# A change to a kernel

A Trainium2 kernel in Tile. Each change is traced through the code before it is run; then its result is given, and at the end why.

## The inputs

From the reference program:

~~~python
D_MODEL = 1024
BATCH = 1
SEQ = 1024
DEPTH = 1
CTX_LEN = 256
GRID_W = 64
RET_HEADS = 4
RET_DK = 64
RET_DV = 128
RET_CHUNK = 128
MLA_HEADS = 4
MLA_NOPE = 128
MLA_ROPE = 64
MLA_V = 128
Q_LORA = 384
KV_LORA = 256
D_MIX = RET_HEADS * RET_DV + MLA_HEADS * MLA_V
D_FF = 4 * D_MODEL
ROPE_BASE = 10000.0
Q_BLOCK = 128
EPS = 1e-6
IN_SPLITS = (RET_HEADS * RET_DK, RET_HEADS * RET_DK, RET_HEADS * RET_DV, RET_HEADS * RET_DV,
             Q_LORA, KV_LORA, MLA_ROPE)
IN_COLS = sum(IN_SPLITS)
SPLIT_POINTS = tuple(int(v) for v in np.cumsum(IN_SPLITS)[:-1])
DEPTH_2 = 2
MIX_WIDTH = D_MODEL
FOURIER_WIDTH = MIX_WIDTH // 2
ATTN_WIDTH = MIX_WIDTH - FOURIER_WIDTH
N_FOURIER_GROUPS = 4
FOURIER_GROUP_DIM = FOURIER_WIDTH // N_FOURIER_GROUPS
N_ATTN_HEADS = 4
HEAD_DIM = ATTN_WIDTH // (2 * N_ATTN_HEADS)
V_HEAD_DIM = 2 * HEAD_DIM
QK_WIDTH = N_ATTN_HEADS * 2 * HEAD_DIM
V_WIDTH = N_ATTN_HEADS * V_HEAD_DIM
ROT_DIM = HEAD_DIM // 4
ROPE_THETA = 500000.0
def setup_inputs(seed=0):
    out = dict(first_inputs(seed))
    for name, value in second_inputs(seed + 1).items():
        if name != "x":
            out[name + "_2"] = value
    return out
def setup_inputs(seed=0):
    import zlib
    import numpy as np
    out = dict(_drawn_inputs(seed))
    spreads = {}
    factors = {'g_attn': 3.582,
     'g_ret': 6.989,
     'g_q_lora': 8.0,
     'w_uq': 2.966,
     'g_kv_lora': 8.0,
     'norm_gain_2': 3.592,
     'q_norm_gain_2': 8.0,
     'k_norm_gain_2': 8.0,
     'lambda_q1_2': 8.0,
     'lambda_q2_2': 3.811,
     'lambda_k2_2': 8.0,
     'subln_gain_2': 6.164}
    for name, (base, spread) in spreads.items():
        noise = np.random.default_rng([zlib.crc32(name.encode()), seed]).standard_normal(out[name].shape)
        drawn = base * np.exp(spread * noise) if base else spread * noise
        out[name] = __import__('jax').numpy.asarray(drawn.astype(out[name].dtype))
    for name, factor in factors.items():
        out[name] = (out[name] * factor).astype(out[name].dtype)
    return out
~~~

## The kernel

This version passes the check below. Parts that the changes do not touch are left out, as marked.

~~~python
import math
from contextlib import ExitStack
import numpy as np
import concourse.bass as bass
import concourse.tile as tile
from concourse import mybir
F = mybir.dt.float32
R = mybir.dt.float32r
AF = mybir.ActivationFunctionType
ALU = mybir.AluOpType
AX = mybir.AxisListType
PSUM = bass.MemoryType.PSUM
DRAM = bass.MemoryType.DRAM
P = 128
D = 1024
SEQ = 1024
CTX = 256
NT = SEQ // P
NC = CTX // P
KD = D // P
FF = 4096
H = 4
EPS = 1e-6
META = 16
L2 = SEQ + META
# ... lines 26 to 31 stand in the diff
    c = {}
    c["ident"] = np.eye(P, dtype=f32)
    freq = (f32(10000.0) ** (-np.arange(16, dtype=f32) / f32(16))).astype(f32)
    row = np.repeat(np.arange(SEQ // 64, dtype=f32), 64)
    col = np.tile(np.arange(64, dtype=f32), SEQ // 64)
    ang = np.concatenate([row[:, None] * freq, col[:, None] * freq], axis=-1).astype(np.float64)
# ... lines 38 to 48 left out
    ang = (np.arange(L2, dtype=f32)[:, None] * inv[None, :]).astype(np.float64)
# ... lines 50 to 53 left out
    s = 0.5 / math.sqrt(L2 * P)
    c["chan"] = np.stack([np.cos(a) * s, np.sin(a) * s], axis=1).astype(f32)
    def ang(l, k):
        return 2 * np.pi * ((l[:, None] * k[None, :]) % L2) / L2
    ke, ko = np.arange(0, HALF + 1, 2), np.arange(1, HALF, 2)
# ... lines 59 to 64 left out
    ):
# ... lines 66 to 71 left out
        tabs.append(t)
# ... lines 73 to 78 left out
class Net:
    def __init__(self, ctx, tc, I, C, out, dbg=None, upto=99):
        self.tc, self.nc, self.I, self.C, self.out = tc, tc.nc, I, C, out
# ... lines 82 to 84 left out
        self.const = self.pool("const")
        self.ps0 = self.pool("ps0", space=PSUM)
        self.sps = ExitStack()
        self.ctx.push(self.sps)
        self.banks(s=4)
        self.dram = self.pool("dram", space=DRAM)
        self.sc1 = ExitStack()
        self.c1 = self.pool("c1", stack=self.sc1, side="right")
# ... lines 93 to 95 left out
        elif upto == 2:
            self.wl.close()
            self.wh.close()
    def pool(self, name, bufs=1, space=None, side=None, stack=None):
        kw = {}
        if space is not None:
            kw["space"] = space
        if space is not DRAM:
            kw["reuse_waits"] = "tile"
        if side:
            kw["side"] = side
        return (stack or self.ctx).enter_context(self.tc.tile_pool(name=name, bufs=bufs, **kw))
    def tile(self, pool, shape, dt=F, tag=None, bufs=None, name=None):
        self.n += 1
        name = f"{name or tag}_{self.n}"
        kw = {}
        if bufs:
            kw["bufs"] = bufs
        return pool.tile(shape, dt, name=name, tag=tag or name, **kw)
    def mark(self, name):
        pass
    def banks(self, **n):
        self.sps.close()
        self.nb = dict(n, j=2, t=2)
        self.ps = self.pool("ps", space=PSUM, stack=self.sps)
# ... lines 121 to 124 left out
        return self.tile(pool, list(shape), F, tag=tag, bufs=self.nb[tag])
    def soon(self):
        return self.tc.high_priority(SOON)
    def dump(self, name, ap, at=lambda d: d):
        if name in self.dbg:
            self.nc.sync.dma_start(at(self.dbg[name]), ap)
    def high(self, eng, dst, src):
        nc = self.nc
        if eng == "pool":
            nc.gpsimd.tensor_scalar(dst, src, 1.0, 1.0, ALU.mult, ALU.mult)
        elif eng == "act":
            nc.scalar.activation(dst, src, AF.Copy)
        else:
            nc.vector.tensor_copy(dst, src)
    def low(self, dst, src, hi, eng="dve"):
        e = self.nc.vector if eng == "dve" else self.nc.gpsimd
        e.tensor_tensor(dst, src, hi.bitcast(F), ALU.subtract)
    def split(self, hi, lo, src, eng="act"):
        self.high(eng, hi, src)
        self.low(lo, src, hi)
    def mm3(self, ps, lh, ll, rh, rl, start, stop):
        nc = self.nc
        nc.tensor.matmul(ps, lh, rh, start=start, stop=False)
        nc.tensor.matmul(ps, lh, rl, start=False, stop=False)
        nc.tensor.matmul(ps, ll, rh, start=False, stop=stop)
    def transpose(self, dst, src):
        n = src.shape[0]
        self.nc.tensor.transpose(dst, src, self.ident[:n, :n])
    def rstd(self, pool, ss, n, rows, k=1, tag="rstd", scale=None, bias=EPS):
        nc = self.nc
        m = self.tile(pool, [P, k], F, tag=tag + "m", bufs=4)
        r = self.tile(pool, [P, k], F, tag=tag + "r", bufs=4)
        nc.vector.tensor_scalar(m[:rows], ss, 1.0 / n, bias, ALU.mult, ALU.add)
        nc.gpsimd.tensor_tensor(r[:rows], m[:rows], self.mhalf[:rows, :k], ALU.pow)
        return r
    def norm_T(self, pool, xt, rows, cols, dst, tag="n", xh=None):
# ... lines 161 to 164 left out
        ss = self.tile(pool, [P, 1], F, tag=tag + "ss", bufs=4)
        nc.scalar.activation(junk[:rows], xt, AF.Square, accum_out=ss[:rows])
        r = self.rstd(pool, ss[:rows], D, rows, tag=tag)
        xh = xt if xh is None else xh
        nc.vector.tensor_scalar(xh[:rows], xt, r[:rows, 0:1], None, ALU.mult)
        a, sh = cols
        for g in range(2):
# ... lines 172 to 175 left out
            for k in range(4):
                kk = 4 * g + k
                if sh is None:
                    if kk % 2:
                        nc.scalar.activation(dst[:, kk, :], tp[:, k, :rows], AF.Copy, scale=a[:, kk:kk + 1])
                    else:
                        nc.vector.tensor_scalar(dst[:, kk, :], tp[:, k, :rows], a[:, kk:kk + 1], None, ALU.mult)
                elif kk % 2:
                    nc.scalar.activation(dst[:, kk, :], tp[:, k, :rows], AF.Identity, scale=a[:, kk:kk + 1], bias=sh[:, kk:kk + 1])
                else:
                    nc.vector.tensor_scalar(dst[:, kk, :], tp[:, k, :rows], a[:, kk:kk + 1], sh[:, kk:kk + 1], ALU.mult, ALU.add)
    def weights(self, pool, src, n, tag, bufs, raw="raw", rawbufs=4, heng="pool", mul=None, rawpool=None, leng="dve"):
        nc = self.nc
        w = self.tile(rawpool or pool, [P, n], F, tag=raw, bufs=rawbufs)
        wv = w
        if len(src.shape) == 3:
            wv = w.rearrange("p (a b) -> p a b", a=src.shape[1])
        nc.sync.dma_start(wv, src)
        if mul is not None:
            nc.gpsimd.tensor_tensor(w, w, mul, ALU.mult)
        h = self.tile(pool, [P, n], R, tag=tag + "H", bufs=bufs)
        l = self.tile(pool, [P, n], R, tag=tag + "L", bufs=bufs)
# ... lines 198 to 200 left out
    def first(self, upto):
        nc, I, C, const = self.nc, self.I, self.C, self.const
        self.mark("start")
        self.ident = self.tile(const, [P, P], F, name="ident")
        nc.sync.dma_start(self.ident, C["ident"])
        self.mhalf = self.tile(const, [P, 16], F, name="mhalf")
        nc.vector.memset(self.mhalf, -0.5)
        self.ones = self.tile(const, [P, P], F, name="ones")
# ... lines 209 to 260 left out
        nc, I = self.nc, self.I
# ... lines 262 to 292 left out
    def decays(self):
        nc, I, C, const = self.nc, self.I, self.C, self.c1
# ... lines 295 to 354 left out
    def mix_one(self, upto):
        nc, I, C, const = self.nc, self.I, self.C, self.c1
# ... lines 357 to 360 left out
        W = I["w_in"][0]
        yT = self.tile(self.dram, [KD, P, SEQ], F, name="yT")
        self.yT = yT
        tiles = [("c", i) for i in range(NC)] + [("x", i) for i in range(NT)]
        self.gates = self.tile(self.dram, [2, D], F, name="gates")
        self.mod_f = self.tile(self.const, [P, 16], F, name="mod_f")
        w1 = ExitStack()
        p1 = self.pool("p1", stack=w1)
        raw = {}
# ... lines 370 to 376 left out
        def load_h(key):
            who, i = key
            src = I["ctx"][0] if who == "c" else I["x"][0]
# ... lines 380 to 389 left out
        def project(h, ws, which, n):
            hh, hl = h
            ps = self.bank("s", (P, n))
            for k in range(KD):
                wh, wl = ws[k][which]
# ... lines 395 to 482 left out
        def ret_out(i, qT, qfT, th):
# ... lines 484 to 505 left out
            on = self.tile(pg2, [P, 4, P], F, tag="on", bufs=2)
# ... lines 507 to 565 left out
        def lora(ps, n, g, hi, lo, sl):
            junk = self.tile(p3, [P, 384], mybir.dt.bfloat16, tag="lj", bufs=2)
            ss = self.tile(p3, [P, 1], F, tag="lss", bufs=4)
# ... lines 569 to 610 left out
        for h in range(H):
            hq.append([self.tile(p2, [P, SEQ], R, name=f"q{x}{h}") for x in "HL"])
            hk.append([self.tile(p2, [P, CTX + SEQ], R, name=f"k{x}{h}") for x in "HL"])
# ... lines 614 to 674 left out
        wa = ExitStack()
        pa = self.pool("pa", stack=wa, side="right")
        NK = NC + NT
        LK = CTX + SEQ
        scale = 1.0 / math.sqrt(192)
        chunks = ((0, 512), (512, 1024), (1024, 1280))
        def scores(h, i):
            sl = slice(i * P, (i + 1) * P)
            sps = []
            mx = self.tile(pa, [P, 4], F, tag="mx", bufs=3)
# ... lines 685 to 698 left out
            sm = self.tile(pa, [P, 4], F, tag="sm", bufs=3)
# ... lines 700 to 715 left out
        def values(h, pr, pT):
# ... lines 717 to 724 left out
            yt = self.tile(pa, [P, 256], F, tag="yt", bufs=1)
            nc.scalar.activation(yt, op, AF.Copy)
            nc.scalar.dma_start(yT[4 + h, :, pr * 256:(pr + 1) * 256], yt)
            self.dump("ym", yt, lambda d: d[h, :, pr * 256:(pr + 1) * 256])
        steps = [(h, i) for h in range(H) for i in range(NT)]
        ps_ = {steps[0]: scores(*steps[0])}
        for n, (h, i) in enumerate(steps):
            if n + 1 < len(steps):
                ps_[steps[n + 1]] = scores(*steps[n + 1])
            if i % 2 == 0:
                pT = [[self.tile(pa, [P, m, 2, P], R, tag=f"pT{m}{x}", bufs=b) for x in "HL"] for m, b in ((4, 3), (4, 3), (2, 1))]
            more(0.55)
            turn(ps_.pop((h, i)), i % 2, pT)
            if i % 2:
                values(h, i // 2, pT)
        more(64)
        wa.close()
        R0.close()
        self.sc1.close()
        wv.close()
        w2.close()
# ... lines 746 to 748 left out
        xm_d = self.tile(self.dram, [SEQ, D], F, name="xm")
        wf = ExitStack()
        ph = self.pool("phf", stack=wf, side="right")
        hH = self.tile(ph, [P, KD, SEQ], R, name="hfH")
        hL = self.tile(ph, [P, KD, SEQ], R, name="hfL")
        wmf = ExitStack()
        pmf = self.pool("pmf", stack=wmf)
        gtf = self.tile(pmf, [P, D], F, name="gtf")
        wo = ExitStack()
        po = self.pool("po", stack=wo)
        wt = [[], []]
        for n in range(2):
            for k in range(KD):
                tag, b = ("woa", 4) if n == 0 and k < 4 else ("wo", 2 * KD - 4)
                wt[n].append(self.weights(po, I["w_out"][0][k * P:(k + 1) * P, n * 512:(n + 1) * 512], 512, tag, b, "raw", 3))
        gta = self.tile(po, [P, D], F, name="gta")
        nc.sync.dma_start(gta, self.gates[0].partition_broadcast(P))
        nc.sync.dma_start(gtf, self.gates[1].partition_broadcast(P))
        def y_load(i):
            sl = slice(i * P, (i + 1) * P)
            yr = self.tile(po, [P, KD, P], F, tag="yr", bufs=2)
            nc.scalar.dma_start(yr, yT[:, :, sl].rearrange("k p t -> p k t"))
            yh = self.tile(po, [P, KD, P], R, tag="yh", bufs=2)
            yl = self.tile(po, [P, KD, P], R, tag="yl", bufs=2)
            self.split(yh, yl, yr, "pool")
            xt = self.tile(po, [P, D], F, tag="xt", bufs=2)
            nc.scalar.dma_start(xt, I["x"][0][sl, :])
            return yh, yl, xt
        def y_post(i, xt):
# ... lines 778 to 780 left out
            xh = self.tile(po, [P, D], F, tag="xh", bufs=1)
            hr = self.tile(po, [P, KD, P], F, tag="hr", bufs=1)
            self.norm_T(po, xt, P, (self.mod_f[:, 8:16], self.mod_f[:, 0:8]), hr, tag="po", xh=xh)
            self.split(hH[:, :, sl], hL[:, :, sl], hr, "pool")
        pw1a = self.pool("pw1a", stack=wf, side="right")
        EARLY = 3
        def ff_first(c, k, pool, tag, n, rawpool, raws):
            return self.weights(pool, I["w_ff1"][0][k * P:(k + 1) * P, c * 512:(c + 1) * 512], 512, tag, n, "raw", raws, rawpool=rawpool)
        nxt = y_load(0)
        for i in range(NT):
            if i == NT // 2:
                w1_early = [ff_first(0, k, pw1a, "f1a", EARLY, po, 3) for k in range(EARLY)]
            yh, yl, xt = nxt
            for n in range(2):
# ... lines 795 to 798 left out
                tm = self.tile(po, [P, 512], F, tag="tm", bufs=2)
                nc.vector.tensor_tensor(tm, ps, gta[:, hs], ALU.mult)
                nc.gpsimd.tensor_tensor(xt[:, hs], xt[:, hs], tm, ALU.add)
# ... lines 802 to 804 left out
        wo.close()
        self.mark("ffn")
        wff = ExitStack()
        pacc = self.pool("pacc", stack=wff)
        wfw = ExitStack()
        pf = self.pool("pf", stack=wfw)
        wraw = ExitStack()
# ... lines 812 to 815 left out
        pw1 = self.pool("pw1", stack=wf, side="right")
        def ff_out(i, hid, w2t):
            hn, o = divmod(i, 4)
            ts = slice(o * P, (o + 1) * P)
            for n in range(2):
# ... lines 821 to 825 left out
                nc.vector.tensor_tensor(d, ps, d, ALU.add)
        def ff_chunk(cidx):
# ... lines 828 to 830 left out
            w2t = [[self.weights(pf, I["w_ff2"][0][f0 + f * P:f0 + (f + 1) * P, n * 512:(n + 1) * 512], 512, "f2", 2 * FB, "raw", 3, mul=gtf[:, n * 512:(n + 1) * 512], rawpool=praw) for f in range(FB)] for n in range(2)]
# ... lines 832 to 835 left out
            for n in range(2):
                ns = slice(n * 512, (n + 1) * 512)
                def part(f, ps, k0, k1):
                    fs = slice(f * P, (f + 1) * P)
                    for k in range(k0, k1):
                        self.mm3(ps, w1t[k][0][:, fs], w1t[k][1][:, fs], hH[:, k, ns], hL[:, k, ns], k == 0, k == KD - 1)
                ready = EARLY if cidx == 0 and n == 0 else 0
                banks = {}
                if ready:
                    for f in range(FB):
                        banks[f] = self.bank("s")
                        part(f, banks[f], 0, ready)
                for f in range(FB):
                    ps = banks[f] if ready else self.bank("s")
# ... lines 850 to 853 left out
                    a = self.tile(pf, [P, 512], R, tag="hidH", bufs=2 * FB)
                    b = self.tile(pf, [P, 512], R, tag="hidL", bufs=2 * FB)
                    self.split(a, b, r, "act")
# ... lines 857 to 863 left out
        wraw.close()
        wf.close()
        self.mark("tail")
        self.open_h(0)
        self.hres = self.tile(self.dram, [L2, D], F, name="hres")
        with ExitStack() as st:
            pe = self.pool("pe", stack=st, side="right")
            gfin = self.tile(pe, [P, D], F, name="gfin")
            nc.sync.dma_start(gfin, I["g_final"].partition_broadcast(P))
            def tail(i):
                xt = acc[i]
                junk = self.tile(pe, [P, D], mybir.dt.bfloat16, tag="junk", bufs=1)
                ss = self.tile(pe, [P, 1], F, tag="ss", bufs=3)
                nc.scalar.activation(junk, xt, AF.Square, accum_out=ss)
                r = self.rstd(pe, ss, D, P, tag="fin")
# ... lines 879 to 881 left out
            mt = self.tile(pe, [P, D], F, name="meta")
            nc.sync.dma_start(mt[:META], I["meta_tokens_2"])
            nc.sync.dma_start(self.hres[0:META, :], mt[:META])
            for i in range(NT):
# ... lines 886 to 888 left out
                if i == 0:
                    self.norm_h(pe, mt, NT, 0)
# ... lines 891 to 893 left out
        wfw.close()
        wff.close()
        wmf.close()
    def where(self, t):
        return (P, META + t * P) if t < NT else (META, 0)
    def open_h(self, li):
        self.wh = ExitStack()
        p = self.pool(f"h{li}", stack=self.wh, side=("right", "left")[li])
        self.hH = self.tile(p, [P, KD, L2], R, name="h2H")
        self.hL = self.tile(p, [P, KD, L2], R, name="h2L")
        self.ng = self.tile(p, [P, D], F, name="ng")
# ... lines 905 to 918 stand in the diff
        def src(raw):
            cols = W[k * P:(k + 1) * P, 512:2048].rearrange("p (s c) -> p s c", s=3)[:, :, h * P:(h + 1) * P]
# ... lines 921 to 927 stand in the diff
    def norm_h(self, pool, xt, t, li):
        n, c0 = self.where(t)
        nc = self.nc
        xh = self.tile(pool, [P, D], F, tag="nxh", bufs=2)
        ss = self.tile(pool, [P, 1], F, tag="nss", bufs=4)
        nc.scalar.activation(xh[:n], xt[:n], AF.Square, accum_out=ss[:n])
        r = self.rstd(pool, ss[:n], D, n, tag="nh")
        nc.vector.scalar_tensor_tensor(xh[:n], xt[:n], r[:n, 0:1], self.ng[:n], ALU.mult, ALU.mult)
        for g in range(2):
# ... lines 937 to 941 left out
            self.split(self.hH[:, ks, c0:c0 + n], self.hL[:, ks, c0:c0 + n], tp[:, :, :n])
    def second(self, upto):
        nc, I, C, const = self.nc, self.I, self.C, self.const
        self.rope2 = self.tile(const, [P, NT + 1, 2, 16], F, name="rope2")
        nc.sync.dma_start(self.rope2[:, 0:NT], C["rope2"][META:].rearrange("(t p) a d -> p t a d", p=P))
        nc.sync.dma_start(self.rope2[:META, NT], C["rope2"][:META])
        for li in range(2):
            self.layer(li)
    def layer(self, li):
        nc, I, C = self.nc, self.I, self.C
        W = I["w_in_2"][li]
        last = li == 1
        linit = 0.8 - 0.6 * math.exp(-0.3 * li)
# ... lines 955 to 969 stand in the diff
        l2 = self.tile(lw, [P, 2], F, name="l2")
        lv4 = lv.rearrange("p (a b) d -> p a b d", b=2)
        nc.vector.tensor_tensor(lv4[:, :, 0, :], lv4[:, :, 0, :], lv4[:, :, 1, :], ALU.mult)
        nc.vector.tensor_reduce(l2, lv4[:, :, 0, :], AX.X, ALU.add)
        nc.scalar.activation(l2, l2, AF.Exp)
        nc.vector.tensor_tensor(neglam, l2[:, 1:2], l2[:, 0:1], ALU.subtract)
        nc.vector.tensor_scalar(neglam, neglam, linit, None, ALU.subtract)
        gqk = self.tile(lw, [P, 2, 64], F, name="gqk")
# ... lines 978 to 996 stand in the diff
                w = st["w"]
                ps = self.bank("j", (P, 384))
                for k in range(KD):
                    self.mm3(ps[:n], hH[:, k, sl], hL[:, k, sl], w[k][0], w[k][1], k == 0, k == KD - 1)
                zr = self.tile(lw, [P, 384], F, tag="zr", bufs=2)
                nc.scalar.activation(zr[:n], ps[:n], AF.Copy)
                st[t] = zr
            def post(t):
                n, c0 = self.where(t)
                sl = slice(c0, c0 + n)
                zr = st.pop(t)
                vh = self.tile(pe, [P, P], R, tag=f"vh{e}", bufs=NT + 1)
                vl = self.tile(pe, [P, P], R, tag=f"vl{e}", bufs=NT + 1)
                self.split(vh[:n], vl[:n], zr[:n, 256:384], "pool")
                vs[t] = (vh, vl)
                z = self.tile(lw, [P, 4, 64], F, tag="z", bufs=3)
                zf = z.rearrange("p a b -> p (a b)")
                nc.scalar.activation(zf[:n], zr[:n, :256], AF.Square)
                ss = self.tile(lw, [P, 4], F, tag="zs", bufs=2)
                nc.vector.tensor_reduce(ss[:n], z[:n], AX.X, ALU.add)
                r = self.rstd(lw, ss[:n], 64, n, k=4, tag="qk")
# ... lines 1018 to 1021 left out
                ta = self.tile(lw, [P, 4, 16], F, tag="rta", bufs=1)
                tb = self.tile(lw, [P, 4, 16], F, tag="rtb", bufs=1)
# ... lines 1024 to 1026 left out
                nc.vector.tensor_tensor(z[:n, :, 0:16], ta[:n], tb[:n], ALU.add)
                zk = self.tile(lw, [P, 2, 2, 64], F, tag="zk", bufs=2)
# ... lines 1029 to 1031 left out
                st[t] = zk
            def stack(t):
                n, c0 = self.where(t)
                sl = slice(c0, c0 + n)
                zk = st.pop(t)
# ... lines 1037 to 1039 left out
                with self.soon():
                    nc.scalar.activation(kst[:, :, sl], tp[:, :, :n], AF.Copy)
                    nc.vector.tensor_tensor(kst[64:128, :, sl], tp[64:128, :, :n], kst[64:128, :, sl].bitcast(F), ALU.subtract)
            def unit(j):
                def f():
                    if j == 0:
                        load()
                    if j <= NT:
                        mm(j)
                    if 1 <= j <= NT + 1:
                        post(j - 1)
                    if j >= 2:
                        stack(j - 2)
# ... lines 1053 to 1073 stand in the diff
                        load()
                    w = st["w"]
                    kind, g = three[j]
                    js = slice(j * P, (j + 1) * P)
                    a, b = n0s[m]
# ... lines 1079 to 1107 stand in the diff
        def softmaxes(h, t, qh, ql):
# ... lines 1109 to 1117 stand in the diff
                    nc.tensor.matmul(ps[:n, :b - a], qh[:, c, :n], kst[:, c, a:b], start=True, stop=False)
                    nc.tensor.matmul(ps[:n, :b - a], ql[:, c, :n], kst[:, c, a:b], start=False, stop=True)
                    nc.vector.tensor_reduce(mx[:n, j:j + 1], ps[:n, :b - a], AX.X, ALU.max)
# ... lines 1121 to 1131 stand in the diff
            nc.vector.scalar_tensor_tensor(st[:n, 3:4], st[:n, 0:1], EPS, st[:n, 0:1], ALU.mult, ALU.mult)
            nc.vector.scalar_tensor_tensor(p[0][:n], p[1][:n], st[:n, 2:3], p[0][:n], ALU.mult, ALU.add)
            return p[0], st
        def turn(t, p, pT, q0):
            n, _ = self.where(t)
            for g in range(3):
# ... lines 1138 to 1143 left out
                with self.soon():
                    self.split(pT[g][0][:nk, :, q0:q0 + n], pT[g][1][:nk, :, q0:q0 + n], tp[:nk, :len(kt), :n])
        def values(h, grp, pT):
            vs = heads[h][1]
            wide = sum(self.where(t)[0] for t in grp)
            op = self.bank("j", (P, NQ))
            for kk in range(NT + 1):
                nk, _ = self.where(kk)
# ... lines 1152 to 1180 stand in the diff
                nc.sync.dma_start(ga[:, 2 * P:wide], g_d[4 + h, :, 0:META])
            tp = self.bank("t", (P, NQ))
            q0 = 0
            for t, (on, _, _) in zip(grp, ons):
                n, _ = self.where(t)
                self.transpose(tp[:, q0:q0 + n], on[:n])
                q0 += n
            with self.soon():
                nc.vector.scalar_tensor_tensor(ya[:, :wide], tp[:, :wide], sub, ga[:, :wide], ALU.mult, ALU.mult)
            nc.scalar.dma_start(y_d[4 + h, :, c0:c0 + 2 * P], ya[:, :2 * P])
            if len(grp) == 3:
                nc.scalar.dma_start(y_d[4 + h, :, 0:META], ya[:, 2 * P:wide])
        wd, w1 = ExitStack(), ExitStack()
        wt = [[], []]
# ... lines 1195 to 1202 stand in the diff
            rems = [self.tile(pd, [P, 4, 96], F, name=f"rem{j}") for j in range(2)]
            def tables():
                for r in rems:
                    nc.gpsimd.memset(r, 0.0)
                ch = self.tile(pd, [P, 2, P], F, name="chtab")
                nc.sync.dma_start(ch, C["chan"])
                wfr = self.tile(pd, [P, 4, P], F, name="wfr")
                nc.sync.dma_start(wfr, I["w_fourier_2"][li].rearrange("g c e -> c g e"))
                for j in range(2):
                    ps = self.bank("j")
                    nc.tensor.matmul(ps, ch[:, j, :], wfr.rearrange("p g e -> p (g e)"), start=True, stop=True)
                    nc.scalar.activation(ab[j], ps, AF.Copy)
# ... lines 1215 to 1221 stand in the diff
                    tl = None
                    if j < 2:
                        tl = self.tile(pd, [P, 262], R, name=f"tl{cl}{j}")
                        self.low(tl, raw, th, "pool")
                    else:
# ... lines 1227 to 1237 stand in the diff
                nc.gpsimd.tensor_tensor(um[:, 1:HALF], u[:, 1:HALF], u[:, L2 - 1:HALF:-1], ALU.subtract)
                tt(x[0][:, 0:QUART], up[:, 0:QUART], up[:, HALF:QUART:-1], ALU.add)
                nc.scalar.activation(x[0][:, QUART:QUART + 1], up[:, QUART:QUART + 1], AF.Copy)
                tt(x[1][:, 0:QUART - 1], um[:, 1:QUART], um[:, HALF - 1:QUART:-1], ALU.subtract)
                tt(x[2][:, 0:QUART], up[:, 0:QUART], up[:, HALF:QUART:-1], ALU.subtract)
                tt(x[3][:, 0:QUART - 1], um[:, 1:QUART], um[:, HALF - 1:QUART:-1], ALU.add)
                nc.scalar.activation(x[3][:, QUART - 1:QUART], um[:, QUART:QUART + 1], AF.Copy)
                rem = rems[g % 2]
                for cl in range(4):
                    k = widths[cl] - 2 * P
                    dst = rem[:, cl, :].rearrange("p (a b) -> p a b", a=3)[:, :, :k]
                    nc.gpsimd.tensor_scalar(dst, rep(x[cl][:, 2 * P:2 * P + k], 3, 1), 1.0, 1.0, ALU.mult, ALU.mult)
                return x, rem
            def mix(g, x, rem):
                out = []
                for j in range(3):
                    n = P if j < 2 else 96
                    ps = self.bank("j", (P, 4, P))
# ... lines 1256 to 1265 stand in the diff
                        nc.vector.tensor_tensor(a[64:96], ps[64:96], a[64:96].bitcast(F), ALU.subtract)
                    out.append((a, b))
                return out
# ... lines 1269 to 1279 stand in the diff
                    cl = 2 * par + z
                    ps = self.bank("j", (P, 262))[:, :nk]
                    tt = tabs[cl]
                    for j in range(2):
                        self.mm3(ps, mt[j][0][:, cl, :], mt[j][1][:, cl, :], tt[j][0][:, :nk], tt[j][1][:, :nk], j == 0, False)
                    nc.tensor.matmul(ps, mt[2][0][:96, cl, :], tt[2][0][:96, :nk], start=False, stop=True)
                    if z == 0:
                        nc.scalar.activation(es[:, :nk], ps, AF.Copy)
                if par == 0:
                    lo, hi, k0 = y[:, 0:HALF + 1:2], y[:, L2 - 2:HALF:-2], 1
                    nl, nh = 261, 259
                else:
                    lo, hi, k0 = y[:, 1:HALF:2], y[:, L2 - 1:HALF:-2], 0
                    nl, nh = 260, 260
# ... lines 1294 to 1329 stand in the diff
        nsteps = len(steps) // H
        def ht(n):
            return steps[n][0], steps[n][2]
        sm_ = {0: softmaxes(*ht(0), *queries(*ht(0)))}
        q_ = {1: queries(*ht(1))}
        made, normed = None, None
# ... lines 1336 to 1354 stand in the diff
            if n + 1 < len(steps):
                with self.tc.high_priority(SOFT):
                    sm_[n + 1] = softmaxes(*ht(n + 1), *q_.pop(n + 1))
            for f in fill[done:done + half]:
                f()
# ... lines 1360 to 1367 left out
            for f in fill[done + half:upto_]:
                f()
            done = upto_
            p, st = sm_.pop(n)
            sts.append(st)
            turn(t, p, pT, q0)
            q0 += self.where(t)[0]
            if t == grp[-1]:
                made = (h, grp, sts, values(h, grp, pT))
        if normed:
# ... lines 1378 to 1390 stand in the diff
        def y_load(t):
            n, c0 = self.where(t)
            sl = slice(c0, c0 + n)
            yr = self.tile(po, [P, KD, P], F, tag="yr", bufs=2)
            nc.sync.dma_start(yr[:, :, :n], y_d[:, :, sl].rearrange("k p t -> p k t"))
            yh = self.tile(po, [P, KD, P], R, tag="yh", bufs=2)
            yl = self.tile(po, [P, KD, P], R, tag="yl", bufs=2)
            self.split(yh[:, :, :n], yl[:, :, :n], yr[:, :, :n], "pool")
            xt = self.tile(po, [P, D], F, tag="xt", bufs=2)
# ... lines 1400 to 1403 left out
        for ti, t in enumerate(todo):
# ... lines 1405 to 1407 left out
            for q in range(2):
# ... lines 1409 to 1412 left out
                nc.vector.tensor_tensor(xt[:n, hs], ps[:n], xt[:n, hs], ALU.add)
# ... lines 1414 to 1419 left out
            else:
                nc.scalar.dma_start(self.hres[sl, :], xt[:n])
                self.norm_h(po, xt, t, 1)
        w1.close()
def program(tc, I, C, out, dbg=None, upto=99):
    with ExitStack() as ctx:
        Net(ctx, tc, I, C, out, dbg, upto)
def kernel(**inputs):
# ... lines 1428 to 1431 left out
    def give(prefix, items):
        got = {}
        for k, v in items.items():
            a = np.ascontiguousarray(v)
            arrays[prefix + k] = a
            got[k] = nc.dram_tensor(prefix + k, a.shape, mybir.dt.from_np(a.dtype), kind="ExternalInput").ap()
        return got
    I = give("in_", inputs)
    C = give("const_", constants())
    out = nc.dram_tensor("out_dram", (SEQ, D), F, kind="ExternalOutput").ap()
# ... lines 1442 to 1445 left out
~~~

## The check

Each version is built for the chip and then run in the instruction-level simulator with its race detector on. The run must end, and the outputs must be finite and agree with the reference within bounds. A version can fail by a data race, a semaphore race, a deadlock, NaN or inf, wrong values, a read of memory that it has not written, or a refusal by the build. The simulator fills memory that was never written with NaN and refuses most reads of bytes that still belong to an earlier tile. Tile gives a tile its slot at its first write; tiles of one tag take their slots in the order in which the code first writes them, while other ready work may be reordered; a deadlock over slots is found when the kernel is built.

## Change 1, to the kernel above

~~~diff
--- before.py
+++ after.py
@@ -26,6 +26,8 @@
 HALF = L2 // 2
 QUART = L2 // 4
 SOON = 100
+MB = 1
+LATE = 3
 SOFT = 0
 def constants():
     f32 = np.float32
@@ -905,14 +907,14 @@
         self.nc.sync.dma_start(self.ng, self.I["norm_gain_2"][li].partition_broadcast(P))
         self.lwa = self.pool(f"lwa{li}", stack=self.wh, side=("right", "left")[li])
         self.li = li
-    def w_split(self, k, src):
+    def w_split(self, k, src, n=384):
         early = k < 4
         raw = self.tile(self.lwa, [P, 384], F, tag="raw", bufs=2)
         src(raw)
-        pool, tag, n = (self.lwa, "wa", 4) if early else (self.lw, "w", KD - 4)
-        a = self.tile(pool, [P, 384], R, tag=tag + "H", bufs=n)
-        b = self.tile(pool, [P, 384], R, tag=tag + "L", bufs=n)
-        self.split(a, b, raw, "pool")
+        pool, tag, m = (self.lwa, "wa", 4) if early else (self.lw, "w", KD - 4)
+        a = self.tile(pool, [P, 384], R, tag=tag + "H", bufs=m)
+        b = self.tile(pool, [P, 384], R, tag=tag + "L", bufs=m)
+        self.split(a[:, :n], b[:, :n], raw[:, :n], "pool")
         return a, b
     def head_w(self, h, k):
         W = self.I["w_in_2"][self.li]
@@ -921,7 +923,8 @@
             self.nc.sync.dma_start(raw.rearrange("p (s c) -> p s c", s=3), cols)
         return self.w_split(k, src)
     def early_w(self):
-        self.first_w = [self.head_w(0, k) for k in range(4)]
+        W = self.I["w_in_2"][self.li]
+        self.first_w = [self.w_split(k, lambda raw: self.nc.sync.dma_start(raw, W[k * P:(k + 1) * P, 0:384])) for k in range(4)]
     def open_w(self, li):
         self.wl = ExitStack()
         self.lw = self.pool(f"lw{li}", stack=self.wl, side=("right", "left")[li])
@@ -955,15 +958,13 @@
         y_d = self.tile(self.dram, [KD, P, L2], F, name="y2")
         g_d = self.tile(self.dram, [KD, P, L2], F, name="gate2")
         q_d = [self.tile(self.dram, [L2, 2, 2, 64], F, name="q2") for _ in range(H)]
-        u_d = self.tile(self.dram, [4, P, L2], F, name="u2")
+        yf_d = self.tile(self.dram, [4, P, L2], F, name="yf2")
         hH, hL = self.hH, self.hL
         tiles = list(range(NT + 1))
         self.open_w(li)
         lw = self.lw
         near, far = ("right", "left") if li == 0 else ("left", "right")
-        wa = ExitStack()
-        pa = self.pool(f"ha{li}", stack=wa, side=far)
-        neglam = self.tile(pa, [P, 1], F, name="neglam")
+        neglam = self.tile(self.const, [P, 1], F, name=f"neglam{li}")
         lv = self.tile(lw, [P, 4, 64], F, name="lv")
         for j, nm in enumerate(("q1", "k1", "q2", "k2")):
             nc.sync.dma_start(lv[:, j, :], I[f"lambda_{nm}_2"][li].partition_broadcast(P))
@@ -978,19 +979,18 @@
         nc.sync.dma_start(gqk[:, 0, :], I["q_norm_gain_2"][li].partition_broadcast(P))
         nc.sync.dma_start(gqk[:, 1, :], I["k_norm_gain_2"][li].partition_broadcast(P))
         nc.vector.tensor_scalar(gqk[:, 0, :], gqk[:, 0, :], 0.125, None, ALU.mult)
-        sub = self.tile(pa, [P, 1], F, name="subg")
+        sub = self.tile(self.const, [P, 1], F, name=f"subg{li}")
         nc.vector.tensor_scalar(sub, self.col[f"sub{li}"], 0.5 * (1.0 - linit), None, ALU.mult)
         heads = {}
         def proj_units(h):
             st = {}
             e = h % 2
-            pe = (lw, pa)[e]
+            pe = lw if e == 0 else self.pa
             kst = self.tile(pe, [P, 2, L2], R, tag=f"kst{e}", bufs=1)
             vs = {}
             heads[h] = (kst, vs)
             def load():
-                early = self.first_w if h == 0 else [self.head_w(h, k) for k in range(4)]
-                st["w"] = early + [self.head_w(h, k) for k in range(4, KD)]
+                st["w"] = [self.head_w(h, k) for k in range(KD)]
             def mm(t):
                 n, c0 = self.where(t)
                 sl = slice(c0, c0 + n)
@@ -1053,21 +1053,21 @@
                 return f
             return [unit(j) for j in range(NT + 3)]
         n0s = ((0, 348), (348, 694), (694, 1040))
-        blocks = [("g", 4), ("f", 0), ("f", 1), ("g", 5), ("f", 2), ("f", 3), ("g", 6), ("g", 0), ("g", 1), ("g", 7), ("g", 2), ("g", 3)]
-        def fg_units(ci):
-            three = blocks[3 * ci:3 * ci + 3]
+        us = {}
+        def fg_units(*three):
             cols = [g * P if b == "f" else 2048 + g * P for b, g in three]
             st = {}
             def load():
                 def src(raw, k):
                     j = 0
-                    while j < 3:
+                    while j < len(three):
                         e = j + 1
-                        while e < 3 and cols[e] == cols[e - 1] + P:
+                        while e < len(three) and cols[e] == cols[e - 1] + P:
                             e += 1
                         nc.sync.dma_start(raw[:, j * P:e * P], W[k * P:(k + 1) * P, cols[j]:cols[j] + (e - j) * P])
                         j = e
-                st["w"] = [self.w_split(k, lambda raw: src(raw, k)) for k in range(KD)]
+                early = self.first_w if three[0] == ("f", 0) else []
+                st["w"] = early + [self.w_split(k, lambda raw: src(raw, k), len(three) * P) for k in range(len(early), KD)]
             def unit(j, m):
                 def f():
                     if j == 0 and m == 0:
@@ -1079,29 +1079,34 @@
                     ps = self.bank("j", (P, 348))[:, :b - a]
                     for k in range(KD):
                         self.mm3(ps, w[k][0][:, js], w[k][1][:, js], hH[:, k, a:b], hL[:, k, a:b], k == 0, k == KD - 1)
+                    if kind == "f":
+                        if m == 0:
+                            us[g] = self.tile(self.pd, [P, L2], F, tag="u", bufs=2)
+                        nc.scalar.activation(us[g][:, a:b], ps, AF.Copy)
+                        return
                     o = self.tile(lw, [P, 348], F, tag="fo", bufs=2)[:, :b - a]
-                    if kind == "f":
-                        nc.scalar.activation(o, ps, AF.Copy)
-                        nc.sync.dma_start(u_d[g, :, a:b], o)
-                    else:
-                        nc.scalar.activation(o, ps, AF.Tanh, scale=0.5)
-                        nc.vector.scalar_tensor_tensor(o, o, 1.0, ps, ALU.add, ALU.mult)
-                        nc.sync.dma_start(g_d[g, :, a:b], o)
+                    nc.scalar.activation(o, ps, AF.Tanh, scale=0.5)
+                    nc.vector.scalar_tensor_tensor(o, o, 1.0, ps, ALU.add, ALU.mult)
+                    if g < 4:
+                        y = self.tile(lw, [P, 348], F, tag="fy", bufs=2)[:, :b - a]
+                        nc.sync.dma_start(y, yf_d[g, :, a:b])
+                        nc.gpsimd.tensor_tensor(o, o, y, ALU.mult)
+                    nc.sync.dma_start((y_d if g < 4 else g_d)[g, :, a:b], o)
                 return f
-            return [unit(j, m) for j in range(3) for m in range(3)]
+            return [unit(j, m) for j in range(len(three)) for m in range(3)]
         groups = [[0, 1], [2, 3], [4, 5], [6, 7]]
         if not last:
             groups[-1] = [6, 7, 8]
         NQ = 2 * P + META
         def queries(h, t):
             n, c0 = self.where(t)
-            zq = self.tile(pa, [P, 2, 2, 64], F, tag="zqd", bufs=2)
+            zq = self.tile(self.pa, [P, 2, 2, 64], F, tag="zqd", bufs=2)
             nc.sync.dma_start(zq[:n], q_d[h][c0:c0 + n])
             tp = self.bank("z", (P, 2, P))
             for c in range(2):
                 self.transpose(tp[:, c, :n], zq[:n, c].rearrange("p a b -> p (a b)"))
-            qh = self.tile(pa, [P, 2, P], R, tag="qh", bufs=3)
-            ql = self.tile(pa, [P, 2, P], R, tag="ql", bufs=3)
+            qh = self.tile(self.pa, [P, 2, P], R, tag="qh", bufs=3)
+            ql = self.tile(self.pa, [P, 2, P], R, tag="ql", bufs=3)
             with self.soon():
                 self.split(qh[:, :, :n], ql[:, :, :n], tp[:, :, :n])
             return qh, ql
@@ -1109,9 +1114,9 @@
             kst = heads[h][0]
             n, c0 = self.where(t)
             p = []
-            sm = self.tile(pa, [P, 2, 4], F, tag="sm", bufs=3)
+            sm = self.tile(self.pa, [P, 2, 4], F, tag="sm", bufs=3)
             for c in range(2):
-                mx = self.tile(pa, [P, 4], F, tag="mx", bufs=4)
+                mx = self.tile(self.pa, [P, 4], F, tag="mx", bufs=4)
                 sps = []
                 for j, (a, b) in enumerate(n0s):
                     ps = self.bank("s", (P, 348))
@@ -1121,11 +1126,11 @@
                     sps.append(ps)
                 nb = mx[:, 3:4]
                 nc.vector.tensor_reduce(nb[:n], mx[:n, 0:3], AX.X, ALU.max, negate=True)
-                pc = self.tile(pa, [P, L2], F, tag="p", bufs=3)
+                pc = self.tile(self.pa, [P, L2], F, tag="p", bufs=3)
                 for j, (a, b) in enumerate(n0s):
                     nc.scalar.activation(pc[:n, a:b], sps[j][:n, :b - a], AF.Exp, bias=nb[:n], accum_out=sm[:n, c, j:j + 1])
                 p.append(pc)
-            st = self.tile(pa, [P, 4], F, tag="st", bufs=6)
+            st = self.tile(self.pa, [P, 4], F, tag="st", bufs=6)
             nc.vector.tensor_reduce(st[:n, 0:2], sm[:n, :, 0:3], AX.X, ALU.add)
             nc.vector.reciprocal(st[:n, 2:3], st[:n, 1:2])
             nc.vector.scalar_tensor_tensor(st[:n, 2:3], st[:n, 0:1], st[:n, 2:3], neglam[:n], ALU.mult, ALU.mult)
@@ -1152,29 +1157,29 @@
                 g, j = divmod(kk, 4)
                 vh, vl = vs[kk]
                 self.mm3(op[:, :wide], vh[:nk], vl[:nk], pT[g][0][:nk, j, :wide], pT[g][1][:nk, j, :wide], kk == 0, kk == NT)
-            ot = self.tile(pa, [P, NQ], F, tag="ot", bufs=2)
+            ot = self.tile(self.pa, [P, NQ], F, tag="ot", bufs=2)
             nc.scalar.activation(ot[:, :wide], op[:, :wide], AF.Copy)
             return ot
         def norms(h, grp, sts, ot):
             tp = self.bank("t", (P, len(grp), P))
             q0, ons = 0, []
-            ss = self.tile(pa, [P, 3], F, tag="oss", bufs=2)
+            ss = self.tile(self.pa, [P, 3], F, tag="oss", bufs=2)
             for j, t in enumerate(grp):
                 n, _ = self.where(t)
                 self.transpose(tp[:n, j, :], ot[:, q0:q0 + n])
                 q0 += n
             for j, (t, st) in enumerate(zip(grp, sts)):
                 n, _ = self.where(t)
-                on = self.tile(pa, [P, P], F, tag="on", bufs=4)
+                on = self.tile(self.pa, [P, P], F, tag="on", bufs=4)
                 nc.scalar.activation(on[:n], tp[:n, j], AF.Square, accum_out=ss[:n, j:j + 1])
-                ons.append((on, n, self.rstd(pa, ss[:n, j:j + 1], P, n, tag="on", bias=st[:n, 3:4])))
+                ons.append((on, n, self.rstd(self.pa, ss[:n, j:j + 1], P, n, tag="on", bias=st[:n, 3:4])))
             for j, (on, n, r) in enumerate(ons):
                 nc.scalar.activation(on[:n], tp[:n, j], AF.Copy, scale=r[:n, 0:1])
             return h, grp, ons
         def outputs(h, grp, ons):
             wide = sum(self.where(t)[0] for t in grp)
-            ya = self.tile(pa, [P, NQ], F, tag="ya", bufs=1)
-            ga = self.tile(pa, [P, NQ], F, tag="ga", bufs=2)
+            ya = self.tile(self.pa, [P, NQ], F, tag="ya", bufs=1)
+            ga = self.tile(self.pa, [P, NQ], F, tag="ga", bufs=2)
             c0 = self.where(grp[0])[1]
             nc.sync.dma_start(ga[:, :2 * P], g_d[4 + h, :, c0:c0 + 2 * P])
             if len(grp) == 3:
@@ -1195,8 +1200,7 @@
         def weights_out(pool, q, k):
             wt[q].append(self.weights(pool, I["w_out_2"][li, k * P:(k + 1) * P, q * 512:(q + 1) * 512], 512, "wo", KD, "raw", 2, leng="pool"))
         def fourier_units():
-            p1 = self.pool(f"po{li}a", stack=w1, side=near)
-            pd = self.pool(f"pd{li}", stack=wd, side=near)
+            pd = self.pd = self.pool(f"pd{li}", stack=wd, side=far)
             ab = [self.tile(pd, [P, 512], F, name=f"chan{j}") for j in range(2)]
             tabs = [[] for _ in range(4)]
             widths = (261, 259, 260, 260)
@@ -1215,7 +1219,7 @@
             def table(cl):
                 for j in range(3):
                     n = P if j < 2 else 96
-                    raw = self.tile(pd, [P, 262], F, tag="traw", bufs=3)
+                    raw = self.tile(pd, [P, 262], F, tag="traw", bufs=2)
                     nc.sync.dma_start(raw[:n], C["dft"][cl, j * P:j * P + n, :])
                     th = self.tile(pd, [P, 262], R, name=f"th{cl}{j}")
                     self.high("pool", th[:n], raw[:n])
@@ -1227,11 +1231,10 @@
                         nc.vector.tensor_tensor(th[32:64], raw[32:64], th[32:64].bitcast(F), ALU.subtract)
                     tabs[cl].append((th, tl))
             def fold(g):
-                u = self.tile(pd, [P, L2], F, tag="u", bufs=2)
-                nc.sync.dma_start(u, u_d[g])
-                x = [self.tile(pd, [P, 2 * P + 5], F, tag=f"fold{j}", bufs=2) for j in range(4)]
-                up = self.tile(pd, [P, HALF + 1], F, tag="up", bufs=2)
-                um = self.tile(pd, [P, HALF + 1], F, tag="um", bufs=2)
+                u = us.pop(g)
+                x = [self.tile(pd, [P, 2 * P + 5], F, tag=f"fold{j}", bufs=1) for j in range(4)]
+                up = self.tile(pd, [P, HALF + 1], F, tag="up", bufs=1)
+                um = self.tile(pd, [P, HALF + 1], F, tag="um", bufs=1)
                 tt = nc.vector.tensor_tensor
                 nc.scalar.activation(up[:, 0:HALF + 1:HALF], u[:, 0:HALF + 1:HALF], AF.Copy)
                 nc.gpsimd.tensor_tensor(up[:, 1:HALF], u[:, 1:HALF], u[:, L2 - 1:HALF:-1], ALU.add)
@@ -1256,10 +1259,10 @@
                     for cl in range(4):
                         lt = x[cl][:, j * P:(j + 1) * P] if j < 2 else rem[:, cl, :]
                         nc.tensor.matmul(ps[:n, cl, :], lt, ab[cl % 2][:, g * P:(g + 1) * P], start=True, stop=True)
-                    a = self.tile(pd, [P, 4, P], R, tag=f"m{j}H", bufs=2)
+                    a = self.tile(pd, [P, 4, P], R, tag=f"m{j}H", bufs=MB)
                     b = None
                     if j < 2:
-                        b = self.tile(pd, [P, 4, P], R, tag=f"m{j}L", bufs=2)
+                        b = self.tile(pd, [P, 4, P], R, tag=f"m{j}L", bufs=MB)
                         self.split(a, b, ps)
                     else:
                         nc.scalar.activation(a[:n], ps[:n], AF.Copy)
@@ -1269,11 +1272,9 @@
             def waves(g, mt, par):
                 if par == 0:
                     y = self.tile(pd, [P, L2], F, tag="yf", bufs=1)
-                    gt = self.tile(pd, [P, L2], F, tag="gf", bufs=1)
-                    nc.sync.dma_start(gt, g_d[g])
-                    st["m'", g] = mt, y, gt
+                    st["m'", g] = mt, y
                 else:
-                    mt, y, gt = mt
+                    mt, y = mt
                 nk = 262 if par == 0 else 260
                 es = self.tile(pd, [P, 262], F, tag="es", bufs=2)
                 for z in range(2):
@@ -1294,36 +1295,62 @@
                 nc.vector.tensor_tensor(lo, es[:, :nl], ps[:, :nl], ALU.subtract)
                 nc.vector.tensor_tensor(hi, es[:, k0:k0 + nh], ps[:, k0:k0 + nh], ALU.add)
                 if par:
-                    nc.gpsimd.tensor_tensor(y, y, gt, ALU.mult)
-                    nc.sync.dma_start(y_d[g], y)
+                    nc.sync.dma_start(yf_d[g], y)
             st = {}
             def folds(g):
                 st["x", g] = fold(g)
             def mixes(g):
                 st["m", g] = mix(g, *st.pop(("x", g)))
-            def both(*fs):
-                def f():
-                    for a in fs:
-                        a()
-                return f
-            units = [both(tables, lambda: folds(0))]
-            units += [(lambda cl=cl: table(cl)) for cl in range(4)]
-            for g in range(5):
-                fs = []
-                if g < 4:
-                    fs.append(lambda g=g: mixes(g))
-                if g < 3:
-                    fs.append(lambda g=g: folds(g + 1))
-                if g:
-                    fs.append(lambda g=g: waves(g - 1, st.pop(("m", g - 1)), 0))
-                    fs.append(lambda g=g: waves(g - 1, st["m'", g - 1], 1))
-                units += fs
-            return units + [(lambda k=k: weights_out(p1, 0, k)) for k in range(KD)]
-        def fdone():
-            wd.close()
+            def wave(g, par):
+                waves(g, st.pop(("m", g)) if par == 0 else st["m'", g], par)
+            return tables, table, folds, mixes, wave
         self.banks(s=3, z=1)
         self.mark(f"l{li}p0")
-        for f in proj_units(0):
+        tables, table, folds, mixes, wave = fourier_units()
+        A = fg_units(("f", 0), ("f", 1), ("f", 2))
+        B = fg_units(("f", 3), ("g", 4), ("g", 5))
+        Q = proj_units(0)
+        for f in A[0:3]:
+            f()
+        tables()
+        table(0)
+        for f in A[3:6]:
+            f()
+        folds(0)
+        table(1)
+        for f in A[6:8]:
+            f()
+        mixes(0)
+        folds(1)
+        table(2)
+        for f in (A[8], B[0]):
+            f()
+        table(3)
+        wave(0, 0)
+        mixes(1)
+        folds(2)
+        for f in B[1:3]:
+            f()
+        wave(0, 1)
+        wave(1, 0)
+        mixes(2)
+        folds(3)
+        for f in B[3:5]:
+            f()
+        wave(1, 1)
+        wave(2, 0)
+        mixes(3)
+        for f in B[5:7]:
+            f()
+        wave(2, 1)
+        B[7]()
+        wave(3, 0)
+        B[8]()
+        wave(3, 1)
+        wd.close()
+        wa = ExitStack()
+        self.pa = self.pool(f"ha{li}", stack=wa, side=far)
+        for f in Q:
             f()
         self.mark(f"l{li}att")
         steps = [(h, gi, t) for h in range(H) for gi, grp in enumerate(groups) for t in grp]
@@ -1336,19 +1363,21 @@
         for n, (h, gi, t) in enumerate(steps):
             if n % nsteps == 0:
                 self.mark(f"l{li}a{h}")
-                if h == 0:
-                    fill = [f for k in range(3) for f in fg_units(k) + proj_units(k + 1)] + fg_units(3)
-                    total, done, span, start = len(fill), 0, 3 * nsteps, n
-                if h == 3:
-                    self.wl.close()
-                    self.wh.close()
-                    self.banks(s=4)
-                    fill = fourier_units()
-                    total, done, span, start = len(fill), 0, nsteps, n
+                if h < 3:
+                    fill = fg_units(("g", (6, 7, 0)[h])) + proj_units(h + 1)
+                else:
+                    fill = fg_units(("g", 1), ("g", 2), ("g", 3))
+                total, done, span, start = len(fill), 0, nsteps if h < 3 else nsteps - LATE, n
+            if n == 4 * nsteps - LATE:
+                self.wl.close()
+                self.wh.close()
+                p1 = self.pool(f"po{li}a", stack=w1, side=near)
+                fill = [(lambda k=k: weights_out(p1, 0, k)) for k in range(KD)]
+                total, done, span, start = KD, 0, 2, n
             grp = groups[gi]
             if t == grp[0]:
-                pT = [[self.tile(pa, [P, 4, NQ], R, tag="pT" + x, bufs=3) for x in "HL"] for _ in range(2)]
-                pT.append([self.tile(pa, [P, 1, NQ], R, tag="pT1" + x, bufs=1) for x in "HL"])
+                pT = [[self.tile(self.pa, [P, 4, NQ], R, tag="pT" + x, bufs=3) for x in "HL"] for _ in range(2)]
+                pT.append([self.tile(self.pa, [P, 1, NQ], R, tag="pT1" + x, bufs=1) for x in "HL"])
                 q0, sts = 0, []
             upto_ = min(-(-total * (n - start + 1) // (span - 1)), total)
             half = (upto_ - done + 1) // 2
@@ -1378,13 +1407,11 @@
             outputs(*normed)
         outputs(*norms(*made))
         wa.close()
-        fdone()
         self.mark(f"l{li}out")
         res = self.hres
         if not last:
             self.open_h(1)
             self.hres = self.tile(self.dram, [L2, D], F, name="hres")
-        self.banks(s=4)
         po = self.pool(f"po{li}", stack=w1, side=near)
         for k in range(KD):
             weights_out(po, 1, k)
~~~

### Trace

**Step 1. The hunks in order.**
- Constants: `MB = 1`, `LATE = 3`.
- `w_split`: new width `n=384`; the buffer count becomes `m`; the split covers `[:, :n]`. Tags `raw`, `waH/L`, `wH/L`.
- `early_w`: preloads columns 0:384 of `w_in_2` for k 0..3 in place of head 0's columns.
- `layer`: `u_d` goes, `yf_d` comes; `neglam` and `sub` move to `self.const`; the pool `pa` becomes `self.pa`, opened later.
- `proj_units.load`: all eight k through `head_w`.
- `fg_units(*three)`: f blocks write `us[g]` (tag `u`, pool `self.pd`, bufs 2); g<4 blocks read `yf_d` into `fy`, multiply, and write `y_d`.
- Attention helpers: `pa` renamed `self.pa`.
- `fourier_units`: pool `pd` on the far side; `traw` 3 to 2; `fold*`, `up`, `um` 2 to 1; `m{j}H/L` 2 to `MB`; `gt` removed; `waves` writes `yf_d`. The function returns callables.
- Head of the layer: a hand-written order of A, B, tables, folds, mixes and waves; then `wd.close()`, opening of `ha`, and Q.
- Step loop: fills per head; the close of `wl`/`wh` and the output weights come at `4 * nsteps - LATE`; `fdone` and two `banks(s=4)` calls are gone.

**Step 2. Weight columns and widths.** Do the preloaded weights match their reader? A starts with `("f", 0)` and its columns are 0, 128, 256, the same as `0:384`. `early` has four entries, and k 4..7 come from `range(len(early), KD)`. For a single block n is 128: `src` writes `raw[:, 0:128]`, the split reads 128, and `js` with j=0 reads 128. No unwritten column is touched.

**Step 3. Weight slots.** `wa` has 4 buffers and `w` has 4. B's load runs inside B[0], after A[8]; Q's load runs after B[8]. Each reload follows, in the code, the last matmul on the older set, so the tags turn over without a cycle.

**Step 4. Names and pools.** `self.pd` is set by `fourier_units()` before `A[0]` runs. `proj_units(0)` takes `lw`, so building Q before `self.pa` exists is harmless. `pd` is closed before `ha` opens on the same side. `wl` then `wh` close at n=33 (layer 0) or n=29 (layer 1), when head 3, whose `kst1` and `v*1` lie in `self.pa`, is the only head left.

**Step 5. Tag `u`, two slots.** us[0] is written in A[0..2] and us[1] in A[3..5]; `folds(0)` follows. us[2] is first written in A[6], after fold 0's reads. us[3] is first written in B[0], after `folds(1)`. `folds(2)` follows A[8] and `folds(3)` follows B[2]. Each fold finds a complete `u`.

**Step 6. `fold*`, `up`, `um`, `yf`, one slot each.** `folds(1)` comes after `mixes(0)`, `folds(2)` after `mixes(1)`, `folds(3)` after `mixes(2)`, so the readers of x precede the next writer. `yf` is first written in `wave(g, 0)` and leaves by DMA in `wave(g, 1)`; `wave(1, 0)` follows `wave(0, 1)`. One slot is enough here.

**Step 7. `m{j}H/L` with `MB = 1`.** Do the same lines hold for m? The tiles of group g are written in `mixes(g)` and read in both waves: `mt[j][0][:, cl, :]` with `cl = 2 * par + z`, so cl 0 and 1 in par 0, cl 2 and 3 in par 1. The issued order is:

`wave(0, 0)`, `mixes(1)`, `folds(2)`, B[1], B[2], `wave(0, 1)`.

`mixes(1)` therefore asks for the only slot of `m0H` while `wave(0, 1)` has yet to read group 0's `m0H`. The slot is freed only by the par=1 matmuls. That alone is no cycle, since ready PE work may be reordered ahead of blocked work. The question is whether those matmuls can become ready.

**Step 8. The PSUM side.** In `mix` each j takes `ps = self.bank("j", (P, 4, P))`, and `waves` takes `ps = self.bank("j", (P, 262))`. `banks` sets `j=2`, and the bank helper passes `bufs=self.nb[tag]`. First writes under tag `j` run in code order:
- mix(1) j=0 matmuls write bank X. The evacuation `self.split(a, b, ps)` writes a new `m0H`, which waits for group 0's `m0H` to be released.
- mix(1) j=1 matmuls write bank Y. Its split waits for `m1H` in the same way.
- mix(1) j=2 needs a third `j` tile, but X and Y are both unevacuated.
- B[1], B[2] and the two `ps` tiles of `wave(0, 1)` come later still under tag `j`.

The matmuls of `wave(0, 1)` need a `j` bank; the bank needs the split of mix(1); the split needs the `m0H` slot; the slot needs the matmuls of `wave(0, 1)`. The loop is closed. `with self.soon()` or priorities cannot break it, because order inside a tag is fixed. With two slots per m tag, mix(1) would have had the other slot, and `mixes(2)` comes after `wave(0, 1)`.

**Step 9. Is the cycle sure?** Both layers run this order with no condition. Group 1 repeats it: `mixes(2)` stands between `wave(1, 0)` and `wave(1, 1)`. The left-out lines of `mix` lie between the printed split and the printed `rem` evacuation and cannot remove group 0's later reads.

**Step 10. DRAM order.** `yf_d[g]` is written in `wave(g, 1)` and read in the ("g", 0..3) units at heads 2 and 3. `g_d[4]` and `g_d[5]` come from B, `g_d[6]` and `g_d[7]` from heads 0 and 1, all before their `outputs`. These close.

**Step 11. Fill counts.** A head's fill is 3+11=14 units. Layer 0 finishes at n=7 of 9. Layer 1 finishes at n=6 of 8, with only `stack(8)` in the second half. Scores of the next head are issued at the following step, so `kst` is complete. Head 3 has 9 units, done at its fifth step (n=31) in layer 0 and its fourth (n=27) in layer 1, before the switch at 33 or 29.

**Step 12. Space.** `pd` adds up to about 66 KB and `ha` to about 75 KB on the same side. Attention holds h 70,656, lwa 15,360, lw about 46,048 and ha about 74,720, in all about 206,784 bytes against about 208 KiB. The rest of `const` and a few `lw` lines are not printed, so the total cannot be finished. Growth there is about 2.8 KB (`fy`). It stays a small risk of a refusal.

**Step 13. Weighing.** The slot cycle of steps 7 and 8 is present on every schedule and is met while the first layer's head is being scheduled. The space risk is only possible. The forecast is a deadlock over the `m` slots and the two `j` banks, found at build.

Verdict before the run: it deadlocks (chance of passing: 6 in 100).

### Result

The version deadlocked.

~~~text
DeadlockException: Deadlock detected!
Tile m0H_2699_13283 (needed by I-13285, InstActivation from kernel.py::138) is waiting for a slot of tag 'm0H' of pool 'pd0' (bufs=1); all of that tag's slots are held by m0H_2638_13074.
Tile raw_2778_13783 (needed by I-13784, InstDMACopy from kernel.py::923) is waiting for a slot of tag 'raw' of pool 'lwa0' (bufs=2); all of that tag's slots are held by raw_2772_13771, raw_2775_13777.
Tile waH_2773_13773 (needed by I-13775, InstTensorScalarPtr from kernel.py::136) is waiting for a slot of tag 'waH' of pool 'lwa0' (bufs=4); all of that tag's slots are held by waH_2661_13160, waH_2664_13167, waH_2667_13174, waH_2670_13181.
Tile j_2704_13296 (needed by I-13297, InstMatmult from kernel.py::1261) is waiting for a slot of tag 'j' of pool 'ps0' (bufs=2); all of that tag's slots are held by j_2698_13278, j_2701_13287.
Tile m1H_2702_13292 (needed by I-13294, InstActivation from kernel.py::138) is waiting for a slot of tag 'm1H' of pool 'pd0' (bufs=1); all of that tag's slots are held by m1H_2641_13083.
If the tiles on a line above must be live at the same time, raise bufs= for their tag or give some of them another tag.
  line 1469, in kernel: with tile.TileContext(nc, schedule_with_timeline_sim=True) as tc:
~~~

## Trying a fix

Steps 7 and 8 found it: `m0H_2699` waits on `m0H_2638`, `m1H_2702` on `m1H_2641`, while `j_2698` and `j_2701` fill both banks. Each `mixes(g + 1)` must follow `wave(g, 1)`; reordering all three spares the 10,240 bytes that `MB = 2` costs.

~~~diff
--- before.py
+++ after.py
@@ -1328,20 +1328,20 @@
         table(3)
         wave(0, 0)
-        mixes(1)
-        folds(2)
         for f in B[1:3]:
             f()
         wave(0, 1)
+        mixes(1)
+        folds(2)
         wave(1, 0)
-        mixes(2)
-        folds(3)
         for f in B[3:5]:
             f()
         wave(1, 1)
+        mixes(2)
+        folds(3)
         wave(2, 0)
-        mixes(3)
         for f in B[5:7]:
             f()
         wave(2, 1)
+        mixes(3)
         B[7]()
         wave(3, 0)
~~~

Every read of group g's m tiles now precedes their next writers, and the `j` banks of `wave(g, 1)` come before those of `mixes(g + 1)`. `folds(g + 2)` still follows `mixes(g + 1)`, and `folds(3)` follows B[2], so the single fold slots and two `u` slots turn over. No byte is added. The unfinished space total of step 12 and faults hidden later in the build remain the risk; a pass is likely. Chance of passing: 80 in 100.

The patched version passed the check.

The run confirms the cure in the simulator; the patched version was not run on a chip. All five one-slot m tags are served by the same reorder, and no byte is added. Given up is issuing `mixes(g + 1)`, and with it `folds(2)` and `folds(3)`, ahead of `wave(g, 1)`; the rest of the change stays. The three moves were run together, so none is proven alone.

## Why change 1 failed

The deciding rule is in the stated build rules: tiles of one tag are first written in the order in which the code writes them. A reader that frees a slot must therefore not need a tile of a tag whose slots are all held by tiles written earlier, when those can be released only after the writer waiting for that slot has run. The starting kernel also placed `mixes(g)` before the second wave of `g - 1`; `bufs=2` on the m tags protected it there.

On a chip. The build stops while the instructions are being ordered, so no program exists and nothing reaches a chip.

The trace in hindsight. The forecast was right, and steps 7 and 8 decided it. The recount agrees: the switch falls at 36 - 3 = 33 and 32 - 3 = 29, a fill is 3 + 11 = 14, and 70,656 + 15,360 + 46,048 + 74,720 = 206,784 bytes. The space doubt of step 12 rested partly on unprinted lines. The patched version differs only in the order of these calls and keeps the same tiles and pools, so that doubt is settled: it fits. Step 9 is false in one clause: no line of `mix` is left out, since the listing and the diff together print all of it. Its conclusion, that group 0's later reads remain, holds. Step 8 relied on a bank helper whose first lines are left out; its `return` line is printed, and the message gives `j` with `bufs=2`.

To carry over. When a change cuts the slots of a tag, find the last reader of the tile whose slot a later tile must take, and check that it is written before the later tile's first writer. If it is not, check whether that reader needs the blocked writer's result, or a slot of another tag, here the PSUM tag `j`, whose slots are all held by tiles that wait for the blocked writer.
